# A change to a kernel

A Trainium2 kernel in raw Bass. Each change is traced through the code before it is run; then its result is given, and at the end why.

## The inputs

From the reference program:

~~~python
D_MODEL = 1024
BATCH = 1
SEQ = 1024
DEPTH = 1
DEC_BATCH = 8
DEC_SEQ = 16
PAST_LEN = 512
CHUNK = 64
HEAD_DIM = 64
A_HEADS = 8
A_KV_HEADS = 2
A_GROUP = A_HEADS // A_KV_HEADS
WINDOW = 128
WINDOW_CHUNKS = WINDOW // CHUNK
B_HEADS = 4
B_VDIM = 2 * HEAD_DIM
N_MEM = 256
X_HEADS = 4
X_HEAD_DIM = D_MODEL // X_HEADS
D_FF = 4 * D_MODEL
ROPE_THETA = 10000.0
EPS = 1e-6
Q_BLOCK = 128
A_Q = A_HEADS * HEAD_DIM
A_KV = A_KV_HEADS * HEAD_DIM
B_QK = B_HEADS * 2 * HEAD_DIM
B_V = B_HEADS * B_VDIM
D_IN = A_Q + 2 * A_KV + 2 * B_QK + B_V
D_MIX = A_Q + B_V
kernel_name = "hybrid_swa_sink_diffattn_stream_step"
_drawn_inputs = setup_inputs
def setup_inputs(seed: int = 0) -> dict:
    key = jax.random.key(seed)
    ks = jax.random.split(key, 32)
    f32 = jnp.float32
    nrm = lambda k, shape, scale: jax.random.normal(k, shape, f32) * scale
    gain = lambda k, shape: 1.0 + 0.02 * jax.random.normal(k, shape, f32)
    return {
        "x_prompt": nrm(ks[0], (BATCH, SEQ, D_MODEL), 1.0),
        "x_sample": nrm(ks[1], (DEC_BATCH, DEC_SEQ, D_MODEL), 1.0),
        "cache_swa_k": nrm(ks[2], (DEPTH, DEC_BATCH, WINDOW, A_KV_HEADS, HEAD_DIM), 1.0),
        "cache_swa_v": nrm(ks[3], (DEPTH, DEC_BATCH, WINDOW, A_KV_HEADS, HEAD_DIM), 1.0),
        "cache_diff_k": nrm(ks[4], (DEPTH, DEC_BATCH, PAST_LEN, B_HEADS, 2, HEAD_DIM), 1.0),
        "cache_diff_v": nrm(ks[5], (DEPTH, DEC_BATCH, PAST_LEN, B_HEADS, B_VDIM), 1.0),
        "cache_mem_k": nrm(ks[6], (DEPTH, DEC_BATCH, N_MEM, X_HEADS, X_HEAD_DIM), 1.0),
        "cache_mem_v": nrm(ks[7], (DEPTH, DEC_BATCH, N_MEM, X_HEADS, X_HEAD_DIM), 1.0),
        "mem_prompt": nrm(ks[8], (BATCH, N_MEM, D_MODEL), 1.0),
        "g_attn": gain(ks[9], (DEPTH, D_MODEL)),
        "w_in": nrm(ks[10], (DEPTH, D_MODEL, D_IN), D_MODEL ** -0.5),
        "a_sinks": nrm(ks[11], (DEPTH, A_HEADS), 1.0),
        "lam_q1": nrm(ks[12], (DEPTH, HEAD_DIM), 0.1),
        "lam_k1": nrm(ks[13], (DEPTH, HEAD_DIM), 0.1),
        "lam_q2": nrm(ks[14], (DEPTH, HEAD_DIM), 0.1),
        "lam_k2": nrm(ks[15], (DEPTH, HEAD_DIM), 0.1),
        "g_subln": gain(ks[16], (DEPTH, B_VDIM)),
        "w_out": nrm(ks[17], (DEPTH, D_MIX, D_MODEL), D_MIX ** -0.5),
        "g_mem": gain(ks[18], (DEPTH, D_MODEL)),
        "w_xkv": nrm(ks[19], (DEPTH, D_MODEL, 2 * D_MODEL), D_MODEL ** -0.5),
        "g_cross": gain(ks[20], (DEPTH, D_MODEL)),
        "w_xq": nrm(ks[21], (DEPTH, D_MODEL, D_MODEL), D_MODEL ** -0.5),
        "w_xo": nrm(ks[22], (DEPTH, D_MODEL, D_MODEL), D_MODEL ** -0.5),
        "g_mlp": gain(ks[23], (DEPTH, D_MODEL)),
        "w_up": nrm(ks[24], (DEPTH, D_MODEL, D_FF), D_MODEL ** -0.5),
        "w_down": nrm(ks[25], (DEPTH, D_FF, D_MODEL), D_FF ** -0.5),
        "g_final": gain(ks[26], (D_MODEL,)),
    }
def setup_inputs(seed=0):
    import zlib
    import numpy as np
    out = dict(_drawn_inputs(seed))
    spreads = {}
    factors = {'g_attn': 2.848,
     'a_sinks': 8.0,
     'lam_q2': 8.0,
     'g_subln': 5.172,
     'g_mem': 2.902,
     'g_cross': 8.0,
     'g_mlp': 3.461,
     'g_final': 2.788}
    for name, (base, spread) in spreads.items():
        noise = np.random.default_rng([zlib.crc32(name.encode()), seed]).standard_normal(out[name].shape)
        drawn = base * np.exp(spread * noise) if base else spread * noise
        out[name] = __import__('jax').numpy.asarray(drawn.astype(out[name].dtype))
    for name, factor in factors.items():
        out[name] = (out[name] * factor).astype(out[name].dtype)
    return out
~~~

## The kernel

This version passes the check below. Parts that the changes do not touch are left out, as marked.

~~~python
from contextlib import ExitStack
import concourse.bass as bass
from concourse import mybir
F32 = mybir.dt.float32
F32R = mybir.dt.float32r
ALU = mybir.AluOpType
ACT = mybir.ActivationFunctionType
AX = mybir.AxisListType
P = 128
D = 1024
KD = D // P
SEQ, DECB, DECS = 1024, 8, 16
PT = SEQ // P
TT = PT + 1
TOK = TT * P
# ... lines 16 to 19 left out
UC = 256
UE = KD * UC
DFF = 4 * D
GF = 2
NG = DFF // (GF * P)
# ... lines 25 to 44 left out
I_X = I_D2 + len(HEADS_2)
# ... lines 46 to 135 left out
def build(nc, a, o):
    ctx = ExitStack()
    with ctx:
# ... lines 139 to 155 left out
        def sem(name):
            return ctx.enter_context(nc.semaphore(name))
# ... lines 158 to 177 left out
        rstd = sb("rstd", [P, 40])
# ... lines 179 to 228 left out
        (qx_stage,), (p_x, pt_x, zx, oc), (sq, hid_lo, hs_lo, h8_hi, h8_lo) = region(
            [("qx_stage", [P, 4, CH], F32)],
            [("p_x", [P, 2, 512], F32), ("pt_x", [P, 2, 512], F32), ("zx", [P, KD, DECB, 32], F32),
             ("oc", [P, 2, 256], F32)],
            [("sq", [P, GF, TOK], F32), ("hid_lo", [P, 2, 4 * P], F32R), ("hs_lo", [P, 3, 2, P], F32R),
             ("h8_hi", [P, GF, P], F32R), ("h8_lo", [P, GF, P], F32R)])
# ... lines 235 to 265 left out
        banks = ctx.enter_context(nc.psum_tensor("banks", [P, 8 * 512], F32))
        ps = [banks[:, 512 * i:512 * i + 512] for i in range(8)]
# ... lines 268 to 281 left out
        s_gain = sem("s_gain")
        s_sq = sem("s_sq")
        s_var = sem("s_var")
        s_rstd = sem("s_rstd")
# ... lines 286 to 353 left out
        s_relu = sem("s_relu")
        s_square = sem("s_square")
# ... lines 356 to 361 left out
        s_hhi = sem("s_hhi")
        s_hlo = sem("s_hlo")
        s_pv = sem("s_pv")
        s_pa = sem("s_pa")
# ... lines 366 to 372 stand in the diff
        U_IN, U_KV, U_OUT, U_XQ, U_XO, U_MLP = 0, 9, 17, 21, 25, 29
        units = ([cols(a["w_in"][0], c) for c in UNIT_ORDER] + [cols(a["w_xkv"][0], c) for c in range(8)]
                 + [cols(a[w][0], c) for w in ("w_out", "w_xq", "w_xo") for c in range(4)])
        assert len(units) == U_MLP
        Q_IN, Q_XQ = 0, Q_OUT + 4 * TT
        Q_XO = Q_XQ + 24
        Q_END = Q_XO + 4 * TT
# ... lines 380 to 385 stand in the diff
            return u % 2
        def wview(buf, u):
            return buf[:, wslot(u), :].rearrange("p (k n) -> p k n", k=KD)
# ... lines 389 to 412 left out
        def bank_of(q):
            if Q_BESIDE <= q < Q_OUT:
                return ps[beside_bank(q)][:, 0:UC]
            return ps[q % 4][:, 0:UC]
        def roped_turn(q):
            u, t = divmod(q - Q_IN, TT)
            return 8 * (u - 1) + t if u in (1, 2) and t < PT else None
        def roped_out(n):
            return ps[4 + n % 4][:, 0:2 * P].rearrange("p (h t) -> p h t", h=2)
        def roped_sets(n):
            slot = 2 if n < PT else 0
            cs = slice((n % PT) * P, (n % PT + 1) * P)
# ... lines 425 to 440 left out
        def stores(q):
# ... lines 442 to 445 left out
            if q >= Q_KV:
                c, t = divmod(q - Q_KV, MT)
                dst = mem_k if c < 4 else mem_v
                return [(dst[t * P:(t + 1) * P, (c % 4) * UC:(c % 4 + 1) * UC], slice(0, UC))]
# ... lines 450 to 467 left out
            dst = p_dst[rows] if t < PT else s_dst
# ... lines 469 to 499 left out
        def scores_before(i, j):
            first = I_X if i >= I_X else 0
            return max((H_AT[m] + k + 1 for m in range(first, i) for k in range(HALVES[STEPS[m][0]])
# ... lines 503 to 509 left out
        def prepared_on(i, j):
            on = [n for n, (m, _, b) in enumerate(PREP_LIST) if I_D2 <= m < i < I_X and b in score_banks(i, j)]
# ... lines 512 to 533 left out
        def out_bank(i):
            if i >= I_X:
                return ps[6 + i % 2]
            return ps[6][:, 0:256]
        def sample_columns(xt, pair):
            return xt[:, :, SEQ + 32 * pair:SEQ + 32 * pair + 32].rearrange("p (h b) t -> p b h t", b=2)
        def turned_back(i):
            return out_bank(i)[:, 0:256].rearrange("p (b h t) -> p b h t", b=2, h=4)
        PHASES = ((None, 0, I_X), (-2, I_X, I_END))
        U_VEC, U_ACT, U_SS, U_HID = 19, 12, 12, 7
# ... lines 544 to 549 stand in the diff
            view = buf.rearrange("p f (q r t) -> p f q r t", q=2, r=2)
            return {"a11": view[:, 0, :, 0, :], "s3": view[:, 0, :, 1, :], "a12": view[:, 1, :, 0, :],
                    "a22": view[:, 1, :, 1, :], "s1": tail[:, 0], "s2": tail[:, 1], "s4": tail[:, 2]}
        end_hi, end_lo = (x[:, 0, 0:1024].rearrange("p (f n) -> p f n", f=2) for x in (xt_hi, xt_lo))
        end_s_hi, end_s_lo = (x[:, 1, 0:768].rearrange("p (m q t) -> p m q t", m=3, q=2) for x in (xt_hi, xt_lo))
        HID = (hid_at(hid_hi, hs_hi), hid_at(hid_lo, hs_lo))
        HID_END = (hid_at(end_hi, end_s_hi), hid_at(end_lo, end_s_lo))
        DOWN = tuple({"b11": d[:, 0, :], "t2": d[:, 1, :], "b21": d[:, 2, :], "b22": d[:, 3, :],
                      "t1": e[:, 0, :], "t3": e[:, 1, :], "t4": e[:, 2, :]}
# ... lines 559 to 561 left out
        def _(sp):
# ... lines 563 to 571 left out
            def load_gain(name):
                g = a[name] if name == "g_final" else a[name][0]
                sp.dma_start(gain[:, :], g.partition_broadcast(P)).then_inc(s_gain, 16)
            def x_tile(t):
                return x_prompt[t * P:(t + 1) * P, :] if t < PT else x_sample
            def load_constants():
                sp.dma_start(pick[:, :], a["c_pick"]).then_inc(s_const, 16)
                sp.dma_start(side[:, :], a["c_side"]).then_inc(s_const, 16)
                for n, name in enumerate(("lam_q1", "lam_k1", "lam_q2", "lam_k2")):
# ... lines 581 to 623 left out
            def load_head_queries_keys(hd):
# ... lines 625 to 629 left out
                for dst, src in ((head_q, q_diff_d[0:SEQ, cs]), (head_k, dk_p[:, cs])):
                    sp.dma_start(dst, src.rearrange("(t p) n -> p t n", p=P)).then_inc(s_head_in[hd % 2], 16)
# ... lines 632 to 638 left out
            sp.wait_ge(s_av, PT)
# ... lines 640 to 728 left out
            sp.wait_ge(s_xs, norm_no(F_N3))
# ... lines 730 to 785 left out
            with sp.Fori(0, NG - 2) as i:
                sp.wait_ge(s_uplo, i * 2 + 2)
                load_up(i + 2)
                sp.wait_ge(s_downlo, i * 2 + 3)
# ... lines 790 to 799 stand in the diff
        def _(pool):
            pool.memset(mhalf[:, :], -0.5).then_inc(s_mhalf, 1)
            pool.wait_ge(s_mhalf, 1)
            def rsqrt(f):
                n = norm_no(f)
                pool.wait_ge(s_sq, n + 1)
                pool.tensor_scalar(rstd[:, n:n + 1], sumsq[:, n:n + 1], 1.0 / D, EPS, ALU.mult, ALU.add).then_inc(s_var, 1)
                pool.wait_ge(s_var, n + 1)
                pool.tensor_tensor(rstd[:, n:n + 1], rstd[:, n:n + 1], mhalf[:, 0:1], ALU.pow).then_inc(s_rstd, 1)
            def store(q):
                pool.wait_ge(s_evac, q + 1)
                src = stage if q < Q_XQ else qx_stage
                for dst, part in stores(q):
                    staged = src[:, q % 4, part]
                    if len(dst.shape) == 3 and dst.shape[0] == P:
                        staged = staged.rearrange("p (g d) -> p g d", d=HD)
                    pool.dma_start(dst, staged).then_inc(s_store[q % 4], 16)
            for t in range(TT):
                rsqrt(F_N1 + t)
# ... lines 819 to 822 left out
            for dst, src in ((sk_s, "cache_swa_k"), (sv_s, "cache_swa_v")):
                old = a[src].rearrange("l b s h d -> (l b) s (h d)")
                pool.dma_start(dst[:, 0:P - DECS, :], old[:, DECS:P, :]).then_inc(s_cache, 16)
            def rsqrt_mem():
                cs = slice(mem_no(0), mem_no(MT))
                pool.wait_ge(s_msq, MT)
                pool.tensor_scalar(rstd[:, cs], sumsq[:, cs], 1.0 / D, EPS, ALU.mult, ALU.add).then_inc(s_mvar, 1)
                pool.wait_ge(s_mvar, 1)
                pool.tensor_tensor(rstd[:, cs], rstd[:, cs], mhalf[:, 0:MT], ALU.pow).then_inc(s_mrstd, 1)
            def head_scale(i):
# ... lines 833 to 835 left out
                pool.tensor_scalar(ovar[:, k, 0:1], osum[:, k, 0:1], 1.0 / P, EPS, ALU.mult, ALU.add).then_inc(s_ovar, 1)
# ... lines 837 to 839 left out
                pool.tensor_tensor(oscale[:, k:k + 1], orstd[:, k, 0:1], rden[:, k, 0:1], ALU.mult).then_inc(s_oscale, 1)
            def store_heads(i):
                kind, x, y = STEPS[i]
                k = slot_of(i)
                if kind == "swa":
                    pool.wait_ge(s_out, i + 1)
                    dst = mix_d[x * P:(x + 1) * P, 0:512].rearrange("p (v j d) -> p v j d", v=2, j=2)[:, :, y, :]
                    pool.dma_start(dst, ostage[:, k, :].rearrange("p (v d) -> p v d", v=2)).then_inc(s_ostore[k], 16)
                    return
                pool.wait_ge(s_ofin, DIFF_NO[i] + 1)
                dst = mix_d[y * P:(y + 1) * P, 512 + x * P:512 + (x + 1) * P]
                pool.dma_start(dst, ostage[:, k, 0:dst.shape[1]]).then_inc(s_ostore[k], 16)
# ... lines 852 to 867 left out
            pool.tensor_scalar(ovar8[:, :], osum8[:, :], 1.0 / P, EPS, ALU.mult, ALU.add).then_inc(s_mix8v, 1)
# ... lines 869 to 873 left out
            for hd in range(4):
                dst = mix_d[SEQ:TOK, 512 + hd * P:512 + (hd + 1) * P].rearrange("(h b q) d -> h q b d", h=2, q=DECS)
                for n in range(2):
                    pool.dma_start(dst[n], o8_rows[n][32 * hd:32 * hd + DECS]).then_inc(s_mix8d, 16)
            for t in range(TT):
                rsqrt(F_N2 + t)
            for q in range(Q_XQ, Q_XO):
                store(q)
            for t in range(TT):
                rsqrt(F_N3 + t)
            def add_copied(g, n, t):
                pool.wait_ge(s_copied, g * U_ACT + (n + 1))
                dst = h[:, t, 0:512]
                pool.tensor_tensor(dst, dst, added[:, n % 2, :], ALU.add).then_inc(s_padd, 1)
            def add_phase(g, phase):
                t = 4 * phase
                for n, tile in enumerate((t, t + 2, t, t + 1, t + 2, t + 3)):
                    if n >= 2:
                        pool.wait_ge(s_padd, g * U_ACT + (6 * phase + n))
                    add_copied(g, 6 * phase + n, tile)
# ... lines 894 to 905 stand in the diff
        @block.scalar
        def _(act):
            def copy(out, in_, **kw):
                return nc.scalar.activation(out, in_, ACT.Copy, **kw)
            def split_hi(u):
# ... lines 911 to 913 left out
                copy(w_hi[:, wslot(u), :], w_raw[:, u % 2, :]).then_inc(s_whi, 1)
            def square(f):
                n = norm_no(f)
                if f < F_MIX:
                    act.wait_ge(s_x[f % 4], 16 * (f // 4 + 1))
                if f >= 2:
                    act.wait_ge(s_tr, 2 * min(f - 1, F_FIN))
                if f >= F_FIN + 2:
                    act.wait_ge(s_sq, n - 1)
                nc.scalar.activation(scaled[:, f % 2, :], feed_source(f), ACT.Square,
                                     accum_out=sumsq[:, n:n + 1]).then_inc(s_sq, 1)
            def turned_hi(f, tok):
                for j in range(2):
                    n = 2 * f + j
                    act.wait_ge(s_tr, n + 1)
                    copy(xt_hi[:, 4 * j:4 * j + 4, tok:tok + P],
                         ps[4 + (n + 2) % 4].rearrange("p (k t) -> p k t", k=4)).then_inc(s_xhi, 1)
# ... lines 931 to 934 left out
            def roped_hi(q):
                n = roped_turn(q)
                if n is not None:
                    act.wait_ge(s_rt, n + 1)
                    copy(roped_sets(n)[0], roped_out(n), scale=1.0 if n < PT else HD ** -0.5).then_inc(s_rthi, 1)
# ... lines 940 to 942 left out
            def first_hi(c):
                act.wait_ge(s_raw_part[c] if c < 3 else s_raw[0], 16)
                cs = slice(512 * c, 512 * c + 512)
                copy(w_hi[:, 0, cs], w_raw[:, 0, cs]).then_inc(s_whi_part if c < 3 else s_whi, 1)
            def second_hi(c):
                act.wait_ge(s_raw[1], 16)
                cs = slice(512 * c, 512 * c + 512)
                copy(w_hi[:, 1, cs], w_raw[:, 1, cs]).then_inc(s_whi_part if c < 3 else s_whi, 1)
            def split_hi_parts(u, parts):
# ... lines 952 to 954 left out
                for c in parts:
# ... lines 956 to 959 left out
                    copy(w_hi[:, wslot(u), cs], w_raw[:, u % 2, cs]).then_inc(s_whi if c == 3 else s_whp, 1)
# ... lines 961 to 991 left out
            def prep_out(n):
# ... lines 993 to 1009 left out
                elif what == "mem":
                    t, j = divmod(k, 2)
                    copy(xm_hi[:, 4 * j:4 * j + 4, t * P:(t + 1) * P], blocks).then_inc(s_memhi, 1)
                    return
                elif what == "head":
                    hd, g = divmod(k, 4)
                    dst = (q_hi if g < 2 else k_hi)[hd]
# ... lines 1017 to 1038 left out
            def turned_out(i):
                kind, x, y = STEPS[i]
                dst = turned[:, i % 2, :] if i < I_X else pt_x[:, i % 2, :]
# ... lines 1042 to 1080 left out
            def out_act(i):
# ... lines 1082 to 1090 left out
                if kind == "crosss":
                    act.wait_ge(s_oct, x + 1)
                    copy(sample_columns(xt_hi, x), turned_back(i)).then_inc(s_ohi, 1)
# ... lines 1094 to 1158 left out
            def up_half_hi(g, half):
# ... lines 1160 to 1163 left out
                copy(w_hi[:, 1, cs], w_raw[:, 1, cs]).then_inc(s_uphi, 1)
            def down_unit_hi(g):
# ... lines 1166 to 1168 left out
                else:
                    act.wait_ge(s_pv, g * U_VEC)
                copy(down_hi, down_raw).then_inc(s_downhi, 1)
                act.wait_ge(s_tdown, g * 3 + 3)
                copy(w3_hi[:, 0:2, :], t_odd)
                copy(w3_hi[:, 2, :], t_four).then_inc(s_downhi, 1)
            def relu(g, c):
                act.wait_ge(s_up, g * 3 + (c + 1))
                src = banks[:, 1024 * (c % 2):1024 * (c % 2) + 1024].rearrange("p (b n) -> p b n", b=2)
                nc.scalar.activation(sq[:, :, c * CH:(c + 1) * CH], src[:, :, 0:CH], ACT.Relu).then_inc(s_relu, 1)
            def squared(g, c):
                act.wait_ge(s_relu, g * 3 + (c + 1))
                cs = slice(c * CH, (c + 1) * CH)
                nc.scalar.activation(sq[:, :, cs], sq[:, :, cs], ACT.Square).then_inc(s_square, 1)
            def hidden_free(g, n):
                if not (isinstance(g, int) and g == 0):
                    act.wait_ge(s_hlo, g * U_HID + (n - U_HID))
            def pair_hi(g, q):
                act.wait_ge(s_mix_hid, g * U_SS + (4 * q + 2))
                cs = slice(2 * P * q, 2 * P * q + 2 * P)
                copy(hid_hi[:, :, cs], sq[:, :, cs]).then_inc(s_hhi, 1)
                act.wait_ge(s_mix_hid, g * U_SS + (4 * q + 4))
                copy(hs_hi[:, :, q, :], s_tmp[:, :, q, :]).then_inc(s_hhi, 1)
            def batch_hi(g, last):
                act.wait_ge(s_mix_hid, g * U_SS + 10)
                copy(end_hi if last else hid_hi, sq[:, :, 4 * P:8 * P]).then_inc(s_hhi, 1)
                act.wait_ge(s_mix_hid, g * U_SS + 12)
                copy(end_s_hi if last else hs_hi, s_tmp).then_inc(s_hhi, 1)
            def single_hi(g):
                if not (isinstance(g, int) and g == 0):
                    act.wait_ge(s_pv, g * U_VEC)
                copy(h8_hi, sq[:, :, SEQ:TOK]).then_inc(s_hhi, 1)
            def product_out(g, n):
                act.wait_ge(s_pa, g * U_ACT + (n + 1))
                if not (isinstance(g, int) and g == 0 and n < 2):
# ... lines 1204 to 1218 stand in the diff
                    act.wait_ge(s_tr, 2 * (F_N3 + TT))
                else:
                    act.wait_ge(s_pa, g * U_ACT)
                pair_hi(g, 0)
                hidden_free(g, 6)
                relu(g, 1)
                squared(g, 1)
                pair_hi(g, 1)
            def group(g):
                up_half_hi(g + 1, 0)
                product_out(g, 0)
                product_out(g, 1)
# ... lines 1231 to 1233 left out
                squared(g, 2)
                for n in range(2, 6):
                    product_out(g, n)
                batch_hi(g, False)
                single_hi(g)
                hidden_free(g + 1, 4)
                relu(g + 1, 0)
                product_out(g, 6)
                product_out(g, 7)
                squared(g + 1, 0)
                for n in range(8, 12):
                    product_out(g, n)
# ... lines 1246 to 1248 left out
            copy(w_hi[:, 1, :], w_raw[:, 1, :]).then_inc(s_whi, 1)
            norm_beside(F_N3, Q_END)
            relu(0, 0)
            squared(0, 0)
            hidden_ahead(0)
            group(0)
            with act.Fori(0, NG - 2) as i:
                group(i + 1)
# ... lines 1257 to 1274 stand in the diff
            V = nc.vector
            rows_done = [0]
            def row(op):
# ... lines 1278 to 1284 left out
            def scale(f, gains):
                n = norm_no(f)
                dve.wait_ge(s_rstd, n + 1)
                dve.wait_ge(s_gain, 16 * gains)
                V.scalar_tensor_tensor(scaled[:, f % 2, :], feed_source(f), rstd[:, n:n + 1], gain[:, :],
                                       ALU.mult, ALU.mult).then_inc(s_xs, 1)
            def turned_lo(f, tok):
                for j in range(2):
                    n = 2 * f + j
                    dve.wait_ge(s_xhi, n + 1)
                    V.tensor_tensor(xt_lo[:, 4 * j:4 * j + 4, tok:tok + P],
                                    ps[4 + (n + 2) % 4].rearrange("p (k t) -> p k t", k=4),
# ... lines 1297 to 1313 left out
            def finish_projection(q):
                bank = bank_of(q)
# ... lines 1316 to 1322 left out
                if not n:
                    V.tensor_copy(stage[:, q % 4, :], bank[:, 0:UC]).then_inc(s_evac, 1)
                    return
                hh = n // HD
                x = bank[:, 0:n].rearrange("p (h s j) -> p h s j", h=hh, s=2)
# ... lines 1328 to 1332 left out
                V.tensor_tensor(ra.rearrange("p (h s j) -> p h s j", h=hh, s=2), x, cos, ALU.mult).then_inc(s_rope, 1)
                V.tensor_tensor(rb.rearrange("p (h s j) -> p h s j", h=hh, s=2), x[:, :, ::-1, :], sin,
                                ALU.mult).then_inc(s_rope, 1)
                if n < UC:
                    V.tensor_copy(stage[:, q % 4, n:UC], bank[:, n:UC]).then_inc(s_rope, 1)
                rope_steps[0] += 2 + (n < UC)
                dve.wait_ge(s_rope, rope_steps[0])
                V.tensor_tensor(stage[:, q % 4, 0:n], ra, rb, ALU.add).then_inc(s_evac, 1)
            def add_residual(q, first):
                c, t = divmod(q - first, TT)
                dst = h[:, t, c * UC:(c + 1) * UC]
                dve.wait_ge(s_gemm, q + 1)
                V.tensor_tensor(dst, dst, ps[q % 4][:, 0:UC], ALU.add).then_inc(s_evac, 1)
            def stage_cross_queries(q):
# ... lines 1347 to 1349 left out
                V.tensor_scalar(qx_stage[:, q % 4, :], ps[q % 4][:, 0:CH], NMEM ** -0.5, None, ALU.mult).then_inc(s_evac, 1)
# ... lines 1351 to 1382 left out
            for n in range(2):
                V.tensor_tensor_reduce(lam_p[:, n, :], lam_in[:, 2 * n, :], lam_in[:, 2 * n + 1, :], 1.0, 0.0,
                                       ALU.mult, ALU.add, lam_s[:, n:n + 1]).then_inc(s_lam, 1)
# ... lines 1386 to 1414 left out
            def scale_mem():
                dve.wait_ge(s_mrstd, 1)
                dve.wait_ge(s_gmem, 16)
                for m in range(MT):
                    n = mem_no(m)
                    V.scalar_tensor_tensor(memsc[:, m, :], memx[:, m, :], rstd[:, n:n + 1], gain_mem,
                                           ALU.mult, ALU.mult).then_inc(s_mxs, 1)
# ... lines 1422 to 1446 left out
            def combine(i):
# ... lines 1448 to 1457 left out
                if kind == "swas":
                    p = prob_parts(i, 0)
                    V.tensor_scalar(p, p, rden[:, k, 0:1], None, ALU.mult).then_inc(s_comb, 1)
                elif kind == "diff":
# ... lines 1462 to 1464 left out
                    V.scalar_tensor_tensor(p0, p1, ratio[:, k, :], p0, ALU.mult, ALU.add).then_inc(s_comb, 1)
                elif kind == "diffs":
                    dve.wait_ge(s_pt, G_AT[i - 1])
                    V.tensor_scalar(pick_c[:, i % 2, :], pick[:, :], rden[:, k, 0:1], lam_row[:, 0:1],
                                    ALU.mult, ALU.mult).then_inc(s_comb, 1)
                else:
                    p = prob_parts(i, 0)
                    V.tensor_tensor(p, p, rden[:, k, 0:n].unsqueeze(2).to_broadcast([P, n, NMEM]),
                                    ALU.mult).then_inc(s_comb, 1)
            def out_dve(i):
                kind, x, y = STEPS[i]
                bank = out_bank(i)
# ... lines 1477 to 1518 left out
            def own_stream(i):
                x = STEPS[i][1]
                o, bank = oc[:, x % 2, :], out_bank(i)
                dve.wait_ge(s_av, i + 1)
                row(V.tensor_scalar(o, bank[:, 0:256], side[:, 0:1], None, ALU.mult))
                V.scalar_tensor_tensor(o, bank[:, 256:512], side[:, 1:2], o, ALU.mult, ALU.add).then_inc(s_oc, 1)
            def head_low(n):
# ... lines 1526 to 1530 left out
                if g < 2:
                    V.scalar_tensor_tensor(q_lo[hd][:, cs], src, HD ** -0.5, q_hi[hd][:, cs].bitcast(F32),
                                           ALU.mult, ALU.subtract).then_inc(s_preplo, 1)
# ... lines 1534 to 1645 left out
            def mixed(g, n, first, count, sums):
                view = sq[:, :, first * P:(first + 2 * count) * P].rearrange("p f (q r t) -> p f q r t", q=count, r=2)
                a11, a21, a12, a22 = (view[:, f, :, r, :] for f in range(2) for r in range(2))
                s1, s2, s4 = (sums[:, m] for m in range(3))
                V.tensor_tensor(s1, a21, a22, ALU.add).then_inc(s_mix_hid, 1)
# ... lines 1651 to 1655 left out
            def pair_mixed(g, q):
                dve.wait_ge(s_square, g * 3 + (q + 1))
                mixed(g, 4 * q, 2 * q, 1, s_tmp[:, :, q:q + 1, :])
            def pair_lo(g, q):
                cs = slice(2 * P * q, 2 * P * q + 2 * P)
                dve.wait_ge(s_hhi, g * U_HID + (2 * q + 1))
                V.tensor_tensor(hid_lo[:, :, cs], sq[:, :, cs], hid_hi[:, :, cs].bitcast(F32), ALU.subtract)\
                    .then_inc(s_hlo, 1)
                dve.wait_ge(s_hhi, g * U_HID + (2 * q + 2))
                V.tensor_tensor(hs_lo[:, :, q, :], s_tmp[:, :, q, :], hs_hi[:, :, q, :].bitcast(F32), ALU.subtract)\
                    .then_inc(s_hlo, 1)
            def batch_mixed(g):
                dve.wait_ge(s_square, g * 3 + 3)
                dve.wait_ge(s_hlo, g * U_HID + 4)
# ... lines 1670 to 1699 stand in the diff
                                       ALU.mult, ALU.mult).then_inc(s_y, 1)
            def hidden_ahead(g):
                pair_mixed(g, 0)
                down_unit_lo(g)
# ... lines 1704 to 1706 left out
            def group(g):
                up_half_lo(g + 1, 0)
                add_some(g, 0, 0, 8)
# ... lines 1710 to 1713 left out
                single_lo(g)
                down_even(g + 1)
                add_some(g, 1, 0, 8)
                add_single(g)
                hidden_ahead(g + 1)
            scale(F_N3 + TT - 1, 3)
# ... lines 1720 to 1722 left out
            down_even(0)
            dve.wait_ge(s_tr, 2 * (F_N3 + TT))
            hidden_ahead(0)
            group(0)
# ... lines 1727 to 1742 stand in the diff
            mm = nc.tensor.matmul
            tr = nc.tensor.transpose
            def turn(f):
# ... lines 1746 to 1750 left out
                else:
                    pe.wait_ge(s_xs, norm_no(f) + 1)
                for j in range(2):
# ... lines 1754 to 1756 left out
                    for k in range(4):
                        blk = 4 * j + k
                        last = tr(ps[4 + (n + 2) % 4][:, k * P:(k + 1) * P], scaled[:, f % 2, blk * P:(blk + 1) * P],
                                  ident[:, :])
                    last.then_inc(s_tr, 1)
            def project(q, u, x_hi_t, x_lo_t, tok, blocks=range(KD)):
# ... lines 1763 to 1766 left out
                for k in blocks:
                    for n, (xt, w) in enumerate(((x_hi_t, hi), (x_hi_t, lo), (x_lo_t, hi))):
# ... lines 1769 to 1898 left out
            def scores(i):
# ... lines 1900 to 1904 left out
                if kind == "swas":
                    pe.wait_ge(*prepared(PREP_NO[("q_swa", PT)]))
                if kind == "swa" and y == 0:
                    pe.wait_ge(*prepared(PREP_NO[("q_swa", x)]))
                if kind == "diff" and x == 0:
                    pe.wait_ge(s_rtlo, PT + y + 1)
# ... lines 1911 to 1921 left out
                if kind == "swa":
                    first = max(x - 1, 0)
# ... lines 1924 to 1992 left out
            def turn_probs(i):
                kind, x, y = STEPS[i]
                pe.wait_ge(s_comb, i + 1)
                if i == 0:
                    pe.wait_ge(s_rtlo, 2 * PT)
# ... lines 1998 to 2090 left out
            def attention(before, first, end):
                for what, _ in PREP.get(before, ()):
                    prep(PREP_NO[what])
                for i in range(first, end + 2):
# ... lines 2095 to 2098 left out
                    if first <= i - 3 < end and STEPS[i - 3][0] == "crosss":
# ... lines 2100 to 2105 left out
                    elif len(beside) > 1:
                        project_beside(beside[0])
                    if first <= i - 2 < end:
# ... lines 2109 to 2114 left out
                    elif len(beside) == 1:
# ... lines 2116 to 2119 left out
                    if first <= i - 1 < end:
# ... lines 2121 to 2126 left out
            for c in range(4):
                pe.wait_ge(s_wlo, U_XQ + c + 1)
                for r in range(6):
# ... lines 2130 to 2134 left out
                    features(ps[q % 4][:, 0:CH], wview(w_hi, U_XQ + c)[:, :, b * P:(b + 1) * P],
# ... lines 2136 to 2142 left out
            def up(g, c, halves=None):
                for b in range(GF):
                    out = ps[2 * (c % 2) + b][:, 0:CH]
                    for k in range(KD):
# ... lines 2147 to 2149 left out
                        for n, (w, xt) in enumerate(((up_hi, xt_hi), (up_hi, xt_lo), (up_lo, xt_hi))):
                            last = mm(out, w[:, k, cols_], xt[:, k, c * CH:(c + 1) * CH],
                                      start=(k == 0 and n == 0), stop=(k == KD - 1 and n == 2))
                    if b == 0 and c == 1 and not (isinstance(g, int) and g == 0):
                        pe.wait_ge(s_hadd, g * U_VEC - 1)
                last.then_inc(s_up, 1)
            def product(bank, x, w, at, begin, hid, done):
                for n, (m, r) in enumerate(((0, 0), (0, 1), (1, 0))):
                    left = hid[m][x] if at is None else hid[m][x][:, at, :]
# ... lines 2159 to 2168 stand in the diff
                if not begun:
                    if phase == 0:
                        pe.wait_ge(s_hadd, vec)
                    pe.wait_ge(s_copied, act_ + (c - 2))
                product(4, "a11", "b11", 0, True, hid, s_pa)
                if not begun:
                    pe.wait_ge(s_copied, act_ + c)
                product(5, "a11", "b11", 1, True, hid, s_pa)
                product(6, "s1", "t1", 0, True, hid, s_pv)
                pe.wait_ge(s_copied, act_ + (c + 1))
                product(4, "s2", "t2", 0, False, hid, s_pv)
                product(7, "s1", "t1", 1, True, hid, s_pv)
                pe.wait_ge(s_copied, act_ + (c + 2))
                product(5, "s2", "t2", 1, False, hid, s_pv)
                pe.wait_ge(s_hadd, vec + (d + 1))
                product(6, "s4", "b22", 0, False, hid, s_pv)
                pe.wait_ge(s_hadd, vec + (d + 2))
                product(4, "s3", "t3", 0, False, hid, s_pv)
                pe.wait_ge(s_hadd, vec + (d + 3))
                product(7, "s4", "b22", 1, False, hid, s_pv)
                pe.wait_ge(s_hadd, vec + (d + 4))
                product(5, "s3", "t3", 1, False, hid, s_pv)
                if single:
                    pe.wait_ge(s_hlo, g * U_HID + 7)
                    pe.wait_ge(s_relu, g * 3 + 2)
                    product(3, 0, "b11", None, True, SINGLE, s_pv)
                pe.wait_ge(s_hadd, vec + (d + 5))
                product(6, "a12", "b21", 0, True, hid, s_pa)
                pe.wait_ge(s_hadd, vec + (d + 6))
                product(4, "a22", "t4", 0, False, hid, s_pa)
                pe.wait_ge(s_hadd, vec + (d + 7))
                product(7, "a12", "b21", 1, True, hid, s_pa)
                pe.wait_ge(s_hadd, vec + (d + 8))
                product(5, "a22", "t4", 1, False, hid, s_pa)
                if single:
                    pe.wait_ge(s_hadd, vec + 17)
                    product(3, 0, "t1", None, False, SINGLE, None)
                    product(3, 1, "b22", None, False, SINGLE, s_pv)
                    pe.wait_ge(s_copied, act_ + 10)
# ... lines 2208 to 2217 stand in the diff
                up(g + 1, 2)
            pe.wait_ge(s_evac, Q_END)
            pe.wait_ge(s_wlo, U_MLP + 1)
            pe.wait_ge(s_xt, 2 * (F_N3 + 6))
# ... lines 2222 to 2225 left out
            pe.wait_ge(s_xt, 2 * (F_N3 + TT))
            pe.wait_ge(s_relu, 1)
            up(0, 2)
# ... lines 2229 to 2236 stand in the diff
_OUTS = [('y_prompt', (1, SEQ, D)), ('y_sample', (DECB, DECS, D)),
         ('swa_k_prompt', (1, 1, P, 2, HD)), ('swa_v_prompt', (1, 1, P, 2, HD)),
         ('diff_k_prompt', (1, 1, SEQ, 4, 2, HD)), ('diff_v_prompt', (1, 1, SEQ, 4, 2 * HD)),
         ('mem_k_prompt', (1, 1, NMEM, 4, 256)), ('mem_v_prompt', (1, 1, NMEM, 4, 256)),
# ... lines 2241 to 2251 left out
    head, which, query = np.arange(P) // 32, np.arange(P) // 16 % 2, np.arange(P) % 16
# ... lines 2253 to 2272 left out
~~~

## The check

Each version is built for the chip and then run in the instruction-level simulator with its race detector on. The run must end, and the outputs must be finite and agree with the reference within bounds. A version can fail by a data race, a semaphore race, a deadlock, NaN or inf, wrong values, a read of memory that it has not written, or a refusal by the build. The simulator fills memory that was never written with NaN and refuses most reads of bytes that still belong to an earlier tile.

## Change 1, to the kernel above

~~~diff
--- before.py
+++ after.py
@@ -366,7 +366,10 @@
         s_hadd = sem("s_hadd")
         s_copied = sem("s_copied")
         s_padd = sem("s_padd")
+        s_hlast = sem("s_hlast")
         s_y = sem("s_y")
+        s_ys = sem("s_ys")
+        s_yp = sem("s_yp")
         s_yd = [sem("s_yd0"), sem("s_yd1")]
         def cols(w, c):
             return w.rearrange("(k p) n -> p k n", p=P)[:, :, c * UC:(c + 1) * UC]
@@ -380,6 +383,8 @@
         F_N1, F_MIX, F_N2, F_N3, F_FIN = 0, 9, 18, 27, 36
         def norm_no(f):
             return f if f < F_MIX else f - TT
+        def final_no(t):
+            return norm_no(F_FIN + FINAL_ORDER.index(t))
         def mem_no(m):
             return 4 * TT + m
         def wslot(u):
@@ -544,6 +549,8 @@
         up_hi, up_lo = (w[:, 1, :].rearrange("p (k n) -> p k n", k=KD) for w in (w_hi, w_lo))
         down_raw = w_raw[:, 0, :].rearrange("p (m n) -> p m n", m=4)
         down_hi, down_lo = (w[:, 0, :].rearrange("p (m n) -> p m n", m=4) for w in (w_hi, w_lo))
+        FINAL_ORDER = (0, 8, 1, 2, 3, 4, 5, 6, 7)
+        BY_POOL = (8, 1, 2)
         square_out = w_raw[:, 1, :].rearrange("p (s n) -> p s n", s=2)
         gain_final = w_raw[:, 0, 0:D]
         def hid_at(buf, tail):
@@ -790,10 +797,13 @@
                 load_down(i + 2)
             sp.wait_ge(s_downlo, 2 * NG - 1)
             sp.dma_start(gain_final, a["g_final"].partition_broadcast(P)).then_inc(s_gain, 16)
-            for t in range(TT):
-                sp.wait_ge(s_y, t + 1)
+            for n, t in enumerate((0, 8, 3, 1, 4, 5, 2, 6, 7)):
+                if t in BY_POOL:
+                    sp.wait_ge(s_yp, BY_POOL.index(t) + 1)
+                else:
+                    sp.wait_ge(s_y, (0, 3, 4, 5, 6, 7).index(t) + 1)
                 dst = y_prompt[t * P:(t + 1) * P, :] if t < PT else y_sample
-                sp.dma_start(dst, h[:, t, :]).then_inc(s_yd[t % 2], 16)
+                sp.dma_start(dst, h[:, t, :]).then_inc(s_yd[n % 2], 16)
             sp.wait_ge(s_yd[0], 16 * 5)
             sp.wait_ge(s_yd[1], 16 * 4)
         @block.gpsimd
@@ -894,12 +904,27 @@
             with pool.Fori(0, NG - 1) as i:
                 add_phase(i, 0)
                 add_phase(i, 1)
-            add_phase(NG - 1, 0)
-            for t in range(4):
-                rsqrt(F_FIN + t)
-            add_phase(NG - 1, 1)
-            for t in range(4, TT):
-                rsqrt(F_FIN + t)
+            def final_gain(t):
+                pool.wait_ge(s_ys, BY_POOL.index(t) + 1)
+                pool.wait_ge(s_gain, 16 * 4)
+                pool.tensor_tensor(h[:, t, :], h[:, t, :], gain_final, ALU.mult).then_inc(s_yp, 1)
+            end = NG - 1
+            add_phase(end, 0)
+            rsqrt(F_FIN)
+            for n, tile in ((6, 4), (7, 6)):
+                pool.wait_ge(s_padd, end * U_ACT + n)
+                add_copied(end, n, tile)
+            rsqrt(F_FIN + 1)
+            rsqrt(F_FIN + 2)
+            final_gain(8)
+            rsqrt(F_FIN + 3)
+            final_gain(1)
+            rsqrt(F_FIN + 4)
+            rsqrt(F_FIN + 5)
+            rsqrt(F_FIN + 6)
+            rsqrt(F_FIN + 7)
+            rsqrt(F_FIN + 8)
+            final_gain(2)
             pool.wait_ge(s_cache, 32)
             for i in range(4):
                 pool.wait_ge(s_store[i], store_count[i])
@@ -1204,15 +1229,21 @@
                     act.wait_ge(s_padd, g * U_ACT + (n - 1))
                 copy(added[:, n % 2, :], ps[(4, 5, 6, 4, 7, 5)[n % 6]]).then_inc(s_copied, 1)
             def final_square(t):
-                vec = (5, 6, 7, 8, 13, 14, 15, 16, 19)[t]
+                vec = (5, 6, 7, 8, 16, 17, 18, 19, 11)[t]
                 act.wait_ge(s_hadd, (NG - 1) * U_VEC + vec)
-                if t < PT:
-                    act.wait_ge(s_padd, (NG - 1) * U_ACT + (3, 4, 5, 6, 9, 10, 11, 12)[t])
-                n = norm_no(F_FIN + t)
-                if t >= 2:
+                if t < 4:
+                    act.wait_ge(s_padd, (NG - 1) * U_ACT + (3, 4, 5, 6)[t])
+                elif t < PT:
+                    act.wait_ge(s_hlast, t - 3)
+                n = final_no(t)
+                if n >= norm_no(F_FIN) + 2:
                     act.wait_ge(s_sq, n - 1)
-                nc.scalar.activation(square_out[:, t % 2, :], h[:, t, :], ACT.Square,
+                nc.scalar.activation(square_out[:, n % 2, :], h[:, t, :], ACT.Square,
                                      accum_out=sumsq[:, n:n + 1]).then_inc(s_sq, 1)
+            def final_by_act(t):
+                n = final_no(t)
+                act.wait_ge(s_rstd, n + 1)
+                copy(h[:, t, :], h[:, t, :], scale=rstd[:, n:n + 1]).then_inc(s_ys, 1)
             def hidden_ahead(g):
                 down_unit_hi(g)
                 if isinstance(g, int) and g == 0:
@@ -1257,18 +1288,22 @@
             end = NG - 1
             hidden_free(end, 7)
             relu(end, 2)
-            squared(end, 2)
             product_out(end, 0)
             product_out(end, 1)
+            squared(end, 2)
+            single_hi(end)
             batch_hi(end, True)
-            single_hi(end)
-            for n in range(2, 8):
+            for n in range(2, 6):
                 product_out(end, n)
-            for t in range(4):
+            final_square(0)
+            product_out(end, 6)
+            product_out(end, 7)
+            for t in FINAL_ORDER[1:4]:
                 final_square(t)
-            for n in range(8, 12):
-                product_out(end, n)
-            for t in range(4, TT):
+            for n, t in enumerate(BY_POOL):
+                final_by_act(t)
+                final_square(n + 3)
+            for t in (6, 7):
                 final_square(t)
         @block.vector
         def _(dve):
@@ -1670,30 +1705,41 @@
                 mixed(g, 8, 4, 2, s_tmp)
             def batch_lo(g, last):
                 hi, lo, hs, ls = (end_hi, end_lo, end_s_hi, end_s_lo) if last else (hid_hi, hid_lo, hs_hi, hs_lo)
-                dve.wait_ge(s_hhi, g * U_HID + 5)
+                dve.wait_ge(s_hhi, g * U_HID + (5 + last))
                 V.tensor_tensor(lo, sq[:, :, 4 * P:8 * P], hi.bitcast(F32), ALU.subtract).then_inc(s_hlo, 1)
-                dve.wait_ge(s_hhi, g * U_HID + 6)
+                dve.wait_ge(s_hhi, g * U_HID + (6 + last))
                 V.tensor_tensor(ls, s_tmp, hs.bitcast(F32), ALU.subtract).then_inc(s_hlo, 1)
-            def single_lo(g):
-                dve.wait_ge(s_hhi, g * U_HID + 7)
+            def single_lo(g, last=False):
+                dve.wait_ge(s_hhi, g * U_HID + (5 if last else 7))
                 V.tensor_tensor(h8_lo, sq[:, :, SEQ:TOK], h8_hi.bitcast(F32), ALU.subtract).then_inc(s_hlo, 1)
             def add_product(g, n, t, half, bank):
                 dst = h[:, t, 512 * half:512 * half + 512]
                 dve.wait_ge(s_pv, g * U_VEC + (n + 1))
                 V.tensor_tensor(dst, dst, ps[bank], ALU.add).then_inc(s_hadd, 1)
-            def add_some(g, phase, first, end):
+            def add_some(g, phase, first, end, base=8):
                 t = 4 * phase
                 for n in range(first, end):
                     if n >= 4:
-                        dve.wait_ge(s_hadd, g * U_VEC + (8 * phase + (2, 1, 4, 3)[n - 4]))
-                    add_product(g, 8 * phase + n, t + (1, 0, 3, 2, 0, 1, 2, 3)[n], 1, (6, 4, 7, 5, 6, 4, 7, 5)[n])
+                        dve.wait_ge(s_hadd, g * U_VEC + (base * phase + (2, 1, 4, 3)[n - 4]))
+                    add_product(g, base * phase + n, t + (1, 0, 3, 2, 0, 1, 2, 3)[n], 1, (6, 4, 7, 5, 6, 4, 7, 5)[n])
             def add_single(g):
                 add_product(g, 16, PT, 0, 3)
                 add_product(g, 17, PT, 1, 3)
                 dve.wait_ge(s_hadd, g * U_VEC + 17)
                 add_product(g, 18, PT, 0, 4)
+            def add_single_last(g):
+                add_product(g, 8, PT, 0, 3)
+                dve.wait_ge(s_hadd, g * U_VEC + 9)
+                add_product(g, 9, PT, 0, 2)
+                add_product(g, 10, PT, 1, 3)
+            def add_last(g):
+                for n, (t, bank) in enumerate(((4, 6), (5, 4), (6, 7), (7, 5))):
+                    dst = h[:, t, 0:512]
+                    dve.wait_ge(s_pa, g * U_ACT + (9 + n))
+                    dve.wait_ge(s_padd, g * U_ACT + 8)
+                    V.tensor_tensor(dst, dst, ps[bank], ALU.add).then_inc(s_hlast, 1)
             def final_scale(t):
-                n = norm_no(F_FIN + t)
+                n = final_no(t)
                 dve.wait_ge(s_rstd, n + 1)
                 dve.wait_ge(s_gain, 16 * 4)
                 V.scalar_tensor_tensor(h[:, t, :], h[:, t, :], rstd[:, n:n + 1], gain_final,
@@ -1727,16 +1773,16 @@
             with dve.Fori(0, NG - 2) as i:
                 group(i + 1)
             end = NG - 1
+            add_some(end, 0, 0, 4)
             batch_mixed(end)
-            add_some(end, 0, 0, 4)
+            add_some(end, 0, 4, 8)
+            single_lo(end, True)
             batch_lo(end, True)
-            single_lo(end)
-            add_some(end, 0, 4, 8)
-            add_some(end, 1, 0, 4)
+            add_single_last(end)
             final_scale(0)
-            add_some(end, 1, 4, 8)
-            add_single(end)
-            for t in range(1, TT):
+            add_some(end, 1, 0, 8, 11)
+            add_last(end)
+            for t in (3, 4, 5, 6, 7):
                 final_scale(t)
         @block.tensor
         def _(pe):
@@ -2159,10 +2205,10 @@
                     last = mm(ps[bank], left, DOWN[r][w], start=(begin and n == 0), stop=True, skip_group_check=True)
                 if done is not None:
                     last.then_inc(done, 1)
-            def pairs(g, phase, hid, single):
+            def pairs(g, phase, hid, single, d, lows):
                 vec, act_ = g * U_VEC, g * U_ACT
-                d, c = 8 * phase, 6 * phase
-                pe.wait_ge(s_hlo, g * U_HID + (4 + 2 * phase))
+                c = 6 * phase
+                pe.wait_ge(s_hlo, g * U_HID + lows)
                 if phase == 0:
                     pe.wait_ge(s_downlo, g * 2 + 2)
                 begun = isinstance(g, int) and g == 0 and phase == 0
@@ -2208,10 +2254,10 @@
                     product(4, 1, "b21", None, True, SINGLE, s_pv)
             SINGLE = tuple({f: x[:, f, :] for f in range(GF)} for x in (h8_hi, h8_lo))
             def group(g):
-                pairs(g, 0, HID, False)
+                pairs(g, 0, HID, False, 0, 4)
                 pe.wait_ge(s_relu, g * 3 + 3)
                 up(g + 1, 0, -1)
-                pairs(g, 1, HID, True)
+                pairs(g, 1, HID, True, 8, 6)
                 pe.wait_ge(s_relu, g * 3 + 2)
                 up(g + 1, 1)
                 pe.wait_ge(s_relu, g * 3 + 4)
@@ -2229,8 +2275,16 @@
             group(0)
             with pe.Fori(0, NG - 2) as i:
                 group(i + 1)
-            pairs(NG - 1, 0, HID, False)
-            pairs(NG - 1, 1, HID_END, True)
+            end = NG - 1
+            pairs(end, 0, HID, False, 0, 4)
+            pe.wait_ge(s_hlo, end * U_HID + 5)
+            pe.wait_ge(s_relu, end * 3 + 2)
+            product(3, 0, "b11", None, True, SINGLE, s_pv)
+            product(2, 1, "b21", None, True, SINGLE, s_pv)
+            pe.wait_ge(s_hadd, end * U_VEC + 9)
+            product(3, 0, "t1", None, False, SINGLE, None)
+            product(3, 1, "b22", None, False, SINGLE, s_pv)
+            pairs(end, 1, HID_END, False, 11, 7)
 _INS = ['x_prompt', 'x_sample', 'cache_swa_k', 'cache_swa_v', 'cache_diff_k', 'cache_diff_v', 'cache_mem_k',
         'cache_mem_v', 'mem_prompt', 'g_attn', 'w_in', 'a_sinks', 'lam_q1', 'lam_k1', 'lam_q2', 'lam_k2', 'g_subln',
         'w_out', 'g_mem', 'w_xkv', 'g_cross', 'w_xq', 'w_xo', 'g_mlp', 'w_up', 'w_down', 'g_final']
~~~

### Trace

1. Hunks in order.
- New semaphores `s_hlast`, `s_ys`, `s_yp`.
- `final_no(t)` maps a tile to its norm column.
- `FINAL_ORDER` and `BY_POOL` are added.
- SP's final stores follow a new order and wait on `s_y` or `s_yp`, alternating `s_yd[n % 2]`.
- Pool replaces its last `add_phase` by two `add_copied` calls, nine `rsqrt` and three `final_gain`.
- ACT: `final_square` has new counts, and `final_by_act` writes `h` scaled by `rstd`.
- ACT's end: `squared(end, 2)` moves after two `product_out` calls, and `single_hi(end)` now precedes `batch_hi(end, True)`.
- DVE: counts in `batch_lo` and `single_lo`, a `base` in `add_some`, plus `add_single_last`, `add_last` and a reordered end.
- PE: `pairs` takes `d` and `lows`; the last group's sample tile uses banks 3 and 2 between the two phases.

2. Numbers: NG = 4096 / 256 = 16, so end = 15. Per group: `U_VEC` 19, `U_ACT` 12, `U_SS` 12, `U_HID` 7. Offsets below are relative to the last group.

3. Do the `s_pv` counts match? Phase 0 gives 1 to 8. Then `product(3, 0, "b11", ...)` gives 9, `product(2, 1, "b21", ...)` 10 and `product(3, 1, "b22", ...)` 11. Phase 1 gives 12 to 19. `add_single_last` waits 9, 10, 11 through `add_product` 8, 9, 10, and `add_some(end, 1, 0, 8, 11)` waits 12 to 19. They match, with the banks in the same order.

4. `s_hadd`: DVE raises 1-8, then 9-11, then 12-19. PE with d = 11 waits 12 to 19 one by one. In `add_some`, n = 4..7 waits 11 + (2, 1, 4, 3) = 13, 12, 15, 14; for tile 4 half 1, n = 1 made 12 and n = 4 waits `13`? The tile tuple is (1,0,3,2,0,1,2,3): n = 4 is tile 4, last written by n = 1, which is count 13. Correct, since n = 0 makes 12.

5. Banks 3 and 2: could ReLU still be reading them? `relu(end, 1)` reads banks 2 and 3, and PE waits `s_relu, end * 3 + 2` before both products. Bank 3 is evacuated by DVE at `s_hadd` 9, and PE waits for 9 before adding t1 into it. The sums give half 0 = b11 + b21 terms, half 1 = b11 + t1 + b22 terms, as before. These close.

6. `s_hhi` in the last group: pairs give 4, `single_hi` 5, `batch_hi` 6 and 7. DVE waits 5 in `single_lo(end, True)`, then 5 + True = 6 and 7 in `batch_lo`. `s_hlo`: pairs 4, single 5, batch 6 and 7; PE waits 5 for the sample tile and `lows` = 7 for phase 1. These agree.

7. What orders the input of `single_hi(end)`? New ACT order:
`product_out(end, 1)`
`squared(end, 2)`
`single_hi(end)`
`squared` writes `sq[:, :, cs]` with cs = 2·CH to 3·CH. TOK is 9·128 = 1152; three chunks cover it, so CH = 384 and the write covers 768:1152. `single_hi` does `copy(h8_hi, sq[:, :, SEQ:TOK])`, columns 1024:1152, all inside that write. Both instructions are ACTIVATEs on one queue.

8. Is there a wait between them on the write's completion? `squared` raises `s_square`. `single_hi` has only `act.wait_ge(s_pv, g * U_VEC)`, which is the previous groups' PE count and says nothing about this square. The condition `isinstance(g, int) and g == 0` is false for 15, so that is the whole guard. No ACT wait on `s_square` is printed in it.

9. What guarded this before? `batch_hi(end, True)` came first: its `act.wait_ge(s_mix_hid, g * U_SS + 10)` is met only after DVE's `batch_mixed`, which waits `s_square, g * 3 + 3`. So the square's completion reached ACT through DVE before `single_hi`. The steady group keeps that order. The last group has lost it, as `batch_hi` now follows.

10. Is queue order enough? The Trainium skill on ScalarE says back-to-back ACTIVATEs overlap by about 93 ns, and the vector engine notes say a same-engine read after write needs a semaphore, with a stale ScalarE accumulator output measured. The kernel itself holds to that: `squared` waits `s_relu`, its own engine's increment, before reading `sq`. So the read of columns 1024:1152 is unordered with the write.

11. Remaining places: `add_last`. Pool adds copies 6 and 7 to tiles 4 and 6. DVE waits `s_padd` 8 and `s_pa` 9..12, with banks 6, 4, 7, 5 for tiles 4, 5, 6, 7, the same pairing as `product_out` 8 to 11. Half 1 is a separate range. `final_square` waits `s_hlast` 1..4 and `s_hadd` 16..19 for tiles 4..7, and 11 for tile 8. Fine.

12. Does the tail deadlock? Pool's `rsqrt(F_FIN)` needs ACT's `final_square(0)`, which needs `s_padd` 3 and `s_hadd` 5, both from phase 0. DVE's `final_scale(0)` needs that result and the gain, which SP loads after `s_downlo`. Later, ACT's `final_by_act(8)` needs Pool's `rsqrt(F_FIN + 1)`, which precedes every `final_gain`. `final_by_act(2)` needs `rsqrt(F_FIN + 3)`, reached after `final_gain(8)`, whose `s_ys` 1 is already given. No cycle appears.

13. New scaled writes of `h`: ACT waits `s_rstd`, which follows `s_sq` of its own square, so the in-place write is ordered behind that read. Pool waits `s_ys`, and SP waits `s_yp`. Stores: five on `s_yd[0]` and four on `s_yd[1]`, matching the last waits. All operands are SBUF for Pool.

14. Weighing: counts, banks and tail waits hold. The one fault is certain on every schedule: ACT's `single_hi(end)` reads `sq[:, :, 1024:1152]` straight after `squared(end, 2)` writes it, with no completion wait. The forecast is that the race detector reports it as a write and a read that nothing orders, before any comparison of values.

Verdict before the run: it fails with a data race (chance of passing: 7 in 100).

### Result

The version failed with a data race.

~~~text
RaceCondition: Single-core race (core 0)
READ(sq) without proper synchronization with prior op WRITE(sq) which is Activation instruction #1209, but this READ is only synchronized with Activation instructions through #1206.
Prior Instruction I-2993 : ACT Activation wait:S[s_relu]>=48 out=[dt.float32@sq_set+768:[[2304, 128], [1152, 2], [1, 384]]] in=[dt.float32@sq_set+768:[[2304, 128], [1152, 2], [1, 384]], 0, 1, 0] func=ActivationFunctionType.Square  update:S[s_square]++1
Current Instruction I-2995 : ACT Activation wait:S[s_pv]>=285 out=[dt.float32r@h8_hi_set:[[256, 128], [1, 256]]] in=[dt.float32@sq_set+1024:[[2304, 128], [1152, 2], [1, 128]], 0, 1, 0] func=ActivationFunctionType.Copy  update:S[s_hhi]++1
~~~

## Trying a fix

Steps 7 to 10 found this fault. The write is `squared(end, 2)`, with its `s_relu` wait at 15·3 + 3 = 48; the read from `sq` offset 1024 is `single_hi(end)`, whose `s_pv` wait is 15·19 = 285. A repair needs ACT to await `s_square` at 48.

~~~diff
--- before.py
+++ after.py
@@ -1292,4 +1292,5 @@
             product_out(end, 1)
             squared(end, 2)
+            act.wait_ge(s_square, end * 3 + 3)
             single_hi(end)
             batch_hi(end, True)
~~~

The square itself raises `s_square` to 48, so the copy into `h8_hi` starts only after that write has landed, and no other engine has to act for the wait to end. No count changes and no cycle can form. The early place of `single_hi(end)` stays. The remaining risk is a second fault in the reordered tail that the first report hid; the counts and bank hand-overs of the last group, recounted, show none. Chance of passing: 88 in 100.

The patched version passed the check.

The patched version passed the check, so no further fault shows in the reordered tail; it was not run on a chip. The patch cures the fault: ACT now waits for its own square before the copy to `h8_hi`. It keeps `single_hi(end)` ahead of `batch_hi(end, True)`. A wait on `s_square` is one repair, not the only one that the fault allows: a wait on `s_mix_hid` at `end * U_SS + 10` before `single_hi(end)` would also prove the square complete, through DVE, as it did before the change. The printed tail shows no other place that needs the same wait.

## Why change 1 failed

Even between two ScalarE instructions, the check demands a wait on the write's completion or an explicit drain before the read. Before the change, `batch_hi(end, True)` brought ACT that proof through `s_mix_hid` and DVE's `batch_mixed`.

The Trainium skill's VectorE page reports stale same-engine reads, among them a VectorE copy of a just-written tail. Stale data from this ScalarE read is possible on a chip, but the version was not run on one.

The trace in hindsight. The forecast was right. Steps 7 to 9 decided it: the overlap of columns 1024:1152 with 768:1152, the lone `s_pv` guard, and the lost path through DVE.

The counts in steps 3, 4, 6 and 11 agree with the code: `s_pv` 9 to 11 then 12 to 19, `s_hadd` 13, 12, 15, 14, `s_hhi` 5 then 6 and 7, and banks 6, 4, 7, 5 for tiles 4 to 7. Step 4 first gives n = 1 the count 12 and then corrects it to 13, which is right.

The patched version, which differs from the failing one only by the added wait, also settles for the simulator steps 5, 11, 12 and 13 on banks 2 and 3, `add_last`, deadlock and the tail's stores.

To carry over. When a change moves an instruction ahead of a neighbour on the same engine, check whether the neighbour's wait was what proved an earlier write complete, and look for another wait before the moved read, on that write's own semaphore or through another engine, that still proves it.
